# A change to a kernel

A Trainium2 kernel in raw Bass. Each change is traced through the code before it is run; then its result is given, and at the end why.

## The inputs

From the reference program:

~~~python
D_MODEL = 1024
BATCH = 1
SEQ = 256
DEPTH = 1
N_MEM = 256
D_MIX = D_MODEL
HEAD_DIM = 64
NSA_HEADS = 8
NSA_KV_HEADS = 2
NSA_WIDTH = NSA_HEADS * HEAD_DIM
NSA_KV_WIDTH = NSA_KV_HEADS * HEAD_DIM
CONV_WIDTH = D_MIX - NSA_WIDTH
CONV_K = 3
CMP_LEN = 32
CMP_STRIDE = 16
CMP_HIDDEN = 256
SEL_LEN = 64
N_SEL = 16
WINDOW = 512
Q_BLK = 128
ROPE_THETA = 10000.0
XATTN_HEADS = 4
XATTN_HEAD_DIM = D_MODEL // XATTN_HEADS
N_EXPERTS = 32
TOP_K = 4
D_FF = D_MODEL
SWIGLU_LIMIT = 7.0
SWIGLU_ALPHA = 1.702
MOE_BLK = 128
RMS_EPS = 1e-5
NEG_INF = -1e30
FORCED = 1e30
IN_SIZES = (NSA_WIDTH, NSA_KV_WIDTH, NSA_KV_WIDTH, NSA_KV_WIDTH, NSA_KV_WIDTH, NSA_KV_WIDTH, NSA_KV_WIDTH, 3 * NSA_HEADS, CONV_WIDTH, CONV_WIDTH, CONV_WIDTH)
IN_COLS = NSA_WIDTH + 6 * NSA_KV_WIDTH + 3 * NSA_HEADS + 3 * CONV_WIDTH
kernel_name = 'hymba_nsa_shortconv_moe_block'
~~~

The reference program's inputs, by name, type and shape:

~~~text
x: float32 [1, 256, 1024]
mem: float32 [1, 256, 1024]
positions: int32 [1, 256]
g_mix_norm: float32 [1, 1024]
w_mix_in: float32 [1, 1024, 2840]
cmp_pos_k: float32 [1, 32, 64]
cmp_pos_v: float32 [1, 32, 64]
cmp_w1_k: float32 [1, 2048, 256]
cmp_b1_k: float32 [1, 256]
cmp_w2_k: float32 [1, 256, 64]
cmp_w1_v: float32 [1, 2048, 256]
cmp_b1_v: float32 [1, 256]
cmp_w2_v: float32 [1, 256, 64]
conv_w: float32 [1, 3, 512]
g_nsa_out: float32 [1, 512]
g_conv_out: float32 [1, 512]
w_mix_out: float32 [1, 1024, 1024]
g_xattn_norm: float32 [1, 1024]
g_mem_norm: float32 [1, 1024]
w_xq: float32 [1, 1024, 1024]
w_xkv: float32 [1, 1024, 2048]
w_xo: float32 [1, 1024, 1024]
g_moe_norm: float32 [1, 1024]
w_router: float32 [1, 1024, 32]
b_router: float32 [1, 32]
w_gate_up: float32 [1, 32, 1024, 2048]
b_gate_up: float32 [1, 32, 2048]
w_down: float32 [1, 32, 1024, 1024]
b_down: float32 [1, 32, 1024]
g_final: float32 [1024]
~~~

## The kernel

This version passes the check below. Parts that the changes do not touch are left out, as marked.

~~~python
import math
import numpy as np
import concourse.bass as bass
from concourse import mybir
from contextlib import ExitStack
F32 = mybir.dt.float32
F32R = mybir.dt.float32r
BF16 = mybir.dt.bfloat16
I32 = mybir.dt.int32
ALU = mybir.AluOpType
ACT = mybir.ActivationFunctionType
AX = mybir.AxisListType.X
P = 128
BANK = 512
D = 1024
S = 256
T = S // P
KC = D // P
HD = 64
G, J = 2, 4
# ... lines 21 to 24 left out
NCMP, CSTR, CLEN, CHID = 15, 16, 32, 256
MC = CLEN * HD // P
XH, XD = 4, 256
E = 32
FF = 1024
LIM, ALPHA = 7.0, 1.702
SLOTS = 64
ROUNDS = S // SLOTS
RING = 11
# ... lines 34 to 42 left out
R_MIX, R_XA, R_MEM, R_MOE, R_NSA, R_CNV, R_B1, R_CW, R_POS, R_END, R_XG = 0, 8, 16, 24, 32, 36, 40, 44, 56, 88, 88
def links(eng, default):
    count = {}
    def link(ins, sem=None):
        sem = default if sem is None else sem
        key = id(sem)
        count[key] = count.get(key, 0) + 1
        ins.then_inc(sem, 1)
        eng.wait_ge(sem, count[key])
    return link
def trunk(nc, x, mem, positions, g_mix_norm, w_mix_in, cmp_pos_k, cmp_pos_v, cmp_w1_k, cmp_b1_k,
# ... lines 54 to 57 left out
    with ctx:
# ... lines 59 to 71 left out
        XM = sb("XM", [P, 4096])
        MK = sb("MK", [P, 2048 + SMALL])
        convT = sb("convT", [P, CC, S])
        A = sb("A", [P, 8192])
        H = sb("H", [P, T, D])
        XMT = sb("XMT", [P, 4096])
        QK = sb("QK", [P, 4096])
        for part, whole in ((QK_p, QK), (R_p, R), (XM_p, XM), (MK_p, MK), (convT_p, convT), (A_p, A), (H_p, H), (XMT_p, XMT)):
            assert nc.lookup_mloc(part).addr == nc.lookup_mloc(whole).addr
        XS_p, MV_p = XM_p[:, 0:2048], XM_p[:, 2048:4096]
        XS = XM[:, 0:2048].rearrange("p (t n) -> p t n", t=T)
        KT = XM[:, 2048:4096].rearrange("p (k n) -> p k n", k=KC)
        mkf = MK[:, 0:2048]
# ... lines 85 to 88 left out
        ROW_AT = [(R, R_p, kc * ROWC) for kc in range(6)] + [(R, R_p, 22528), (A, A_p, ROWB * ROWC)]
# ... lines 90 to 113 left out
        prm = sb("prm", [P, R_END + KC])
        ones = sb("ones", [P, 1])
        eps = sb("eps", [P, 1])
        ss = sb("ss", [P, 4])
        rst = sb("rst", [P, 4])
# ... lines 119 to 125 left out
        QA, KA = QK[:, 0:2048], QK[:, 2048:4096]
# ... lines 127 to 132 left out
        qT = QA[:, 1024:2048].rearrange("p (j n) -> p j n", j=J)
# ... lines 134 to 179 left out
        UNITS_X, UNITS_V, UNITS, UNITS_O = 3 * KC, 5 * KC, 7 * KC, 9 * KC
# ... lines 181 to 212 left out
        U_FIRST = 2
        U_AT = {0: 6, 1: 3, 2: 5, 3: 4, 4: 4, 5: 4, 6: 4}
        U_AHEAD = 5
        KV_AFTER = {0: 0, 2: 2, 4: 4, 6: 6}
# ... lines 217 to 221 left out
        h_hi = XMT_p[:, 0:2048].rearrange("p (k n) -> p k n", k=KC)
        h_lo = XMT_p[:, 2048:4096].rearrange("p (k n) -> p k n", k=KC)
# ... lines 224 to 230 stand in the diff
        b_raw = convT[:].rearrange("p c n -> p (c n)")[:, 0:BD]
        b_dense = XMT[:, 2048:2048 + 3 * BD // 2].bitcast(BF16).rearrange("p (k n) -> p k n", k=3)
        b_prt = A[0:96, 4096:4096 + BW // 2].bitcast(BF16)
        gcl, ucl, sgm, hmf, orow = (A[:, 5632 + 512 * i:6144 + 512 * i] for i in range(5))
# ... lines 235 to 241 stand in the diff
        xgT = cvf[:, 0:512].rearrange("p (m n) -> p m n", m=KC)
        selT = cvf[:, 512:768]
        selx = cvf[:, 768:896].rearrange("p (t n) -> p t n", t=T)
# ... lines 245 to 249 left out
        bdiff = cvf[0:96, 896:960]
        bsel = cvf[0:96, 960:992].bitcast(BF16)
        lead = cvf[0:96, 992:992 + E]
        rtf = A[:, 7680:8192]
        rank = rtf[:, 0:SLOTS]
        lg = rtf[:, 64:128].rearrange("p (t e) -> p t e", t=T)
        gt = rtf[:, 128:192].rearrange("p (t e) -> p t e", t=T)
        eq = rtf[:, 192:256].rearrange("p (t e) -> p t e", t=T)
        cum = rtf[:, 256:320].rearrange("p (t e) -> p t e", t=T)
        gex = rtf[:, 320:384].rearrange("p (t e) -> p t e", t=T)
        top = rtf[:, 384:400].rearrange("p (t e) -> p t e", t=T)
        need, gsum, gneg = rtf[:, 400:402], rtf[:, 402:404], rtf[:, 404:406]
# ... lines 262 to 267 stand in the diff
        flg = sb("flg", [1, ROUNDS], I32)
        tri = cvf[:, 256:384]
# ... lines 270 to 276 left out
        ps = ctx.enter_context(nc.psum_tensor("ps", [P, 8 * BANK], F32))
        def bank(i, n=1):
            return ps[:, i * BANK:(i + n) * BANK]
        G_BANK, U_BANK, O_BANK, X_BANK, Y_BANK = 0, 1, 2, 3, 4
# ... lines 281 to 291 left out
        ld_bias, act_part = sem("ld_bias"), sem("act_part")
# ... lines 293 to 295 left out
        pool_moe = sem("pool_moe")
# ... lines 297 to 319 left out
        pe_two, dve_two, act_two = sem("pe_two"), sem("dve_two"), sem("act_two")
        act_sp, dve_sp = sem("act_sp"), sem("dve_sp")
        act_rt, dve_rt = sem("act_rt"), sem("dve_rt")
        pe_s2, dve_m2, act_e2, dve_sum2 = sem("pe_s2"), sem("dve_m2"), sem("act_e2"), sem("dve_sum2")
        pe_xo, dve_h2 = sem("pe_xo"), sem("dve_h2")
        pe_lg, dve_ng, act_gx, dve_g, pe_cnt, dve_flg = (sem("pe_lg"), sem("dve_ng"), sem("act_gx"), sem("dve_g"),
                                                        sem("pe_cnt"), sem("dve_flg"))
        arrived = [sem(f"arrived{i}") for i in range(RING)]
        freed = sem("freed")
        m_selx, m_selg, m_bsel, m_gath, m_xg = sem("m_selx"), sem("m_selg"), sem("m_bsel"), sem("m_gath"), sem("m_xg")
# ... lines 330 to 332 left out
        m_y, m_xr, m_xT = sem("m_y"), sem("m_xr"), sem("m_xT")
# ... lines 334 to 345 left out
        CNV_GROUP = [(0, 2), (0, 2), (1, 3), (1, 3), (1, 3), (2, 3), (2, 3), (2, 3)]
        TWO = {x: n + 1 for n, x in enumerate([
# ... lines 348 to 353 stand in the diff
        A_EXP, B_EXP = E - 2, E - 1
        G_EXP = A_EXP - 2 * RING
# ... lines 356 to 363 left out
        def ring_slot(k, j):
            return fill_no(k, j) % RING
# ... lines 366 to 374 left out
        with nc.Block() as block:
            @block.sync
            def _(sp):
# ... lines 378 to 422 left out
                def fill(e, j, slot):
                    if j < GU_FILLS:
                        src = w_gate_up[0, e, j * 2 * P:(j + 1) * 2 * P, :].rearrange("o (p c) n -> p (o c n)", c=2)
                    else:
                        f = (j - GU_FILLS) * 4 * P
                        src = w_down[0, e, f:f + 4 * P, :].rearrange("o (p c) n -> p (o c n)", c=4)
                    return sp.dma_start(ring[slot], src)
                def fill_half(n, h):
                    k, j = STREAM[n]
                    c = slice(h, h + 1) if j < GU_FILLS else slice(2 * h, 2 * h + 2)
                    if j < GU_FILLS:
                        src = w_gate_up[0, k:k + 1, j * 2 * P:(j + 1) * 2 * P, :].rearrange("o (p c) n -> p (o c) n", c=2)
                    else:
                        f = (j - GU_FILLS) * 4 * P
                        src = w_down[0, k:k + 1, f:f + 4 * P, :].rearrange("o (p c) n -> p (o c) n", c=4)
# ... lines 438 to 440 left out
                for n, (k, j) in enumerate(STREAM):
                    if n == FILLS * G_EXP + 2:
                        sp.wait_ge(dve_flg, 1)
                        more = sp.value_load(flg[0:1, 1:2], min_val=0, max_val=1)
                        with sp.If(more > 0):
                            with sp.Fori(0, ROUNDS - 1) as r:
                                on = sp.value_load(flg[0:1, bass.ds(r + 1, 1)], min_val=0, max_val=1)
                                with sp.If(on > 0):
                                    with sp.Fori(0, E) as e:
                                        for i in range(FILLS):
                                            sp.wait_ge(g_freed, r * (E * FILLS) + e * FILLS + i + 1)
# ... lines 452 to 457 stand in the diff
                    if n == 5:
                        sp.wait_ge(pe_s2, T)
# ... lines 460 to 474 stand in the diff
                        for h in range(2):
# ... lines 476 to 481 stand in the diff
                        fill_half(n, 0)
# ... lines 483 to 503 left out
            def _(pool):
# ... lines 505 to 544 left out
                link(nc.gpsimd.iota(iot.rearrange("p (s n) -> p s n", s=2), pattern=[[0, 2], [1, SLOTS]], base=0,
                                    channel_multiplier=0, allow_small_or_imprecise_dtypes=True), pool_moe)
# ... lines 547 to 552 left out
                link(nc.gpsimd.iota(rank, pattern=[[1, SLOTS]], base=1, channel_multiplier=0,
                                    allow_small_or_imprecise_dtypes=True), pool_moe)
                link(nc.gpsimd.iota(koff, pattern=[[-SLOTS, ROUNDS]], base=-1, channel_multiplier=0,
                                    allow_small_or_imprecise_dtypes=True), pool_moe)
# ... lines 557 to 562 stand in the diff
                def root(t, src, junk):
                    link(nc.scalar.activation(junk, src, ACT.Square, accum_out=ss[:, t:t + 1]))
                    return nc.scalar.activation(rst[:, t:t + 1], ss[:, t:t + 1], ACT.Sqrt, bias=eps[:], scale=1.0 / D)
# ... lines 566 to 568 left out
                def x_high(b):
# ... lines 570 to 572 left out
                    for a in range(2):
                        c = 2 * b + a
                        nc.scalar.activation(x_hi[:, c, :], bank(3 + 4 * (b % 2))[:, a * S:(a + 1) * S], ACT.Copy,
                                             scale=gmx[:, c:c + 1]).then_inc(act_xhi, 1)
                def row_high(kc):
# ... lines 578 to 580 left out
                    base, _, at = ROW_AT[kc]
# ... lines 582 to 693 left out
                def kv_out(i):
                    q, t = i // T, i % T
                    act.wait_ge(pe_unit, (q + 4) * KC)
                    dst = MV if q < 2 else k_rows
                    nc.scalar.activation(dst[:, t, (q % 2) * BANK:(q % 2 + 1) * BANK], bank(UNIT_BANKS[3 + q][t]), ACT.Copy,
                                         scale=rst[:, 2 + t:3 + t]).then_inc(act_kv, 1)
# ... lines 700 to 737 left out
                def o_high(t):
                    act.wait_ge(pe_pv, t + 1)
                    o = bank(7 if t == 0 else 3).rearrange("p (j n) -> p j n", j=J)
                    for j in range(J):
                        nc.scalar.activation(mix_hi[0][:, j, t * P:(t + 1) * P], o[:, j, :], ACT.Copy,
                                             scale=prm[:, R_NSA + j:R_NSA + j + 1]).then_inc(act_thi, 1)
# ... lines 744 to 749 left out
                for n in range(T * J):
# ... lines 751 to 754 left out
                        pt_out(n - 1)
# ... lines 756 to 761 stand in the diff
                            hidden_exp()
# ... lines 763 to 765 left out
                    if n == 3:
# ... lines 767 to 773 stand in the diff
                        weight_high(i)
                        i += 1
                act.wait_ge(pe_ss, 1)
                nc.scalar.activation(gsr[:, 0:2], bank(3)[:, 0:2], ACT.Sqrt, bias=eps[:], scale=1.0 / CONVW).then_inc(act_sst, 1)
# ... lines 778 to 785 left out
                nc.scalar.activation(gsr[:, 2:4], bank(2)[:, 0:2], ACT.Sqrt, bias=eps[:], scale=1.0 / NSA).then_inc(act_sst, 1)
                def second(what, t, b, dst, scale=None):
                    act.wait_ge(pe_two, TWO[what, t])
                    nc.scalar.activation(dst, bank(b), ACT.Copy, scale=1.0 if scale is None else scale).then_inc(act_two, 1)
                def split_high(what, t, dst):
# ... lines 791 to 802 stand in the diff
                    unit_high(u)
                for t in range(T):
                    act.wait_ge(dve_h1, T + t + 1)
                    root(t, H[:, t, :], sq_junk[t]).then_inc(act_rt, 1)
# ... lines 807 to 810 left out
                act.wait_ge(dve_rt, 1)
# ... lines 812 to 823 left out
                def pv_second(t):
                    act.wait_ge(pe_two, TWO["pv", t])
                    act.wait_ge(dve_sum2, t + 1)
                    for h in (2, 3):
                        ins = nc.scalar.activation(XS[:, t, h * XD:(h + 1) * XD], bank(4 * t + 3)[:, (h - 2) * XD:(h - 1) * XD],
# ... lines 829 to 845 left out
                nc.scalar.copy(b_dense[:, 2, :], b_raw).then_inc(act_part, 1)
                pv_second(1)
                for u in range(UNITS_O + 6, UNITS_O + 8):
                    unit_high(u)
# ... lines 850 to 870 stand in the diff
                    act.wait_ge(freed, FILLS * (k + 1))
                    nc.scalar.copy(orow, bank(O_BANK)).then_inc(m_o, 1)
# ... lines 873 to 876 left out
                with act.If(more > 0):
                    with act.Fori(0, ROUNDS - 1) as r:
                        on = act.value_load(flg[0:1, bass.ds(r + 1, 1)], min_val=0, max_val=1)
                        with act.If(on > 0):
                            with act.Fori(0, E) as e:
                                act.wait_ge(g_gath, r * (2 * E) + e * 2 + 1)
                                nc.scalar.copy(hmf, bank(X_BANK)).then_inc(g_sg, 1)
                                act.wait_ge(g_gcl, r * E + e + 1)
                                nc.scalar.activation(sgm, gcl, ACT.Sigmoid, scale=ALPHA).then_inc(g_sg, 1)
                                act.wait_ge(g_tr, r * E + e + 1)
                                nc.scalar.copy(hmf, bank(O_BANK)).then_inc(g_hT, 1)
                                act.wait_ge(g_freed, r * (E * FILLS) + e * FILLS + FILLS + SPARE)
                                nc.scalar.copy(orow, bank(O_BANK)).then_inc(g_o, 1)
                for k in range(G_EXP, A_EXP):
# ... lines 891 to 897 stand in the diff
                act.wait_ge(m_gcl, B_EXP + 1)
                nc.scalar.activation(sgm, gcl, ACT.Sigmoid, scale=ALPHA).then_inc(m_sg, 1)
                link(nc.scalar.activation(rst[:, 2:3], eps[:], ACT.Sqrt))
                act.wait_ge(m_tr, B_EXP + 1)
                nc.scalar.copy(sgm, bank(X_BANK)).then_inc(m_hT, 1)
                act.wait_ge(freed, DN_A)
                nc.scalar.copy(orow, bank(O_BANK)).then_inc(m_o, 1)
                act.wait_ge(freed, FILLS * E)
                nc.scalar.copy(orow_b, bank(U_BANK)).then_inc(m_o, 1)
# ... lines 907 to 912 left out
            def _(dve):
# ... lines 914 to 931 left out
                def unit_low(u):
                    dve.wait_ge(act_uhi, u + 1)
                    if UNITS <= u < UNITS_O:
                        V.scalar_tensor_tensor(low(u), raw(u), prm[:, R_XA + u % KC:R_XA + u % KC + 1], high(u),
                                               ALU.mult, ALU.subtract).then_inc(dve_ulo, 1)
                    else:
                        V.tensor_tensor(low(u), raw(u), high(u), ALU.subtract).then_inc(dve_ulo, 1)
# ... lines 939 to 1192 left out
                for u in range(UNITS, UNITS + 2):
                    unit_low(u)
                o_low(1)
                for u in range(UNITS + 2, UNITS + 4):
# ... lines 1197 to 1207 stand in the diff
                def reciprocal_root(t, i):
                    dve.wait_ge(act_rt, T * i + t + 1)
                    link(V.reciprocal(rst[:, t:t + 1], rst[:, t:t + 1]), dve_rt)
                def first_half(x, t):
                    return x[:, t, 0:4, :].rearrange("p c n -> p (c n)")
                def split_low(what, t, high, low):
                    for h in range(2):
                        dve.wait_ge(act_sp, SPLIT[what, t] + h + 1)
# ... lines 1216 to 1248 left out
                def pv_first(t):
# ... lines 1250 to 1253 left out
                    V.tensor_tensor(XS[:, t, 0:BANK].rearrange("p (h n) -> p h n", h=2),
                                    bank(4 * t + 2).rearrange("p (h n) -> p h n", h=2),
                                    csm[:, XH * t:XH * t + 2].unsqueeze(2).to_broadcast([P, 2, XD]), ALU.mult
                                    ).then_inc(dve_two, 1)
                first("pT", 0, 0, P2T[:, 0, 0:2].rearrange("p h m n -> p (h m n)"))
                max2(1)
                for u in range(UNITS_O, UNITS_O + 3):
                    unit_low(u)
                pv_first(0)
                first("pT", 1, 4, P2T[:, 1, 0:2].rearrange("p h m n -> p (h m n)"))
# ... lines 1264 to 1284 stand in the diff
                    link(V.tensor_scalar(eq[:, t, :], lg[:, t, :], fourth, None, ALU.is_equal))
                    V.tensor_tensor_scan(cum[:, t, :], eq[:, t, :], zer, -4.0, ALU.add, ALU.add)
                    link(V.tensor_reduce(need[:, t:t + 1], gt[:, t, :], AX, ALU.add, negate=True))
                    link(V.scalar_tensor_tensor(eq[:, t, :], cum[:, t, :], need[:, t:t + 1], eq[:, t, :], ALU.is_le, ALU.mult))
                    link(V.tensor_tensor(gt[:, t, :], gt[:, t, :], eq[:, t, :], ALU.add), dve_g)
                    link(V.tensor_scalar(gneg[:, t:t + 1], top[:, t, 0:1], -1.0, None, ALU.mult), dve_ng)
                token_rows(0, 0)
# ... lines 1292 to 1307 stand in the diff
                                         koff.unsqueeze(2).to_broadcast([P, ROUNDS, E]), ALU.add))
                def build_selx(dst, c):
# ... lines 1310 to 1312 left out
                def build_selg(dst, c, e):
                    for t in range(T):
                        yield V.tensor_scalar(dst[:, t, :], iot, keys[:, t, c], gtab[:, t, e], ALU.is_equal, ALU.mult)
                def xg_out(dst):
                    return V.tensor_tensor(dst, bank(U_BANK).rearrange("p (m n) -> p m n", m=KC),
# ... lines 1318 to 1338 stand in the diff
                    link(ins, m_selg)
                dve.wait_ge(pe_cnt, T + 1)
# ... lines 1341 to 1344 left out
                def expert(k):
# ... lines 1346 to 1350 left out
                    V.scalar_tensor_tensor(ucl, ucl, 1.0, gcl, ALU.add, ALU.mult).then_inc(m_swi, 1)
                    dve.wait_ge(m_swi, 2 * k + 2)
# ... lines 1353 to 1359 stand in the diff
                    if k + 2 < E:
                        for ins in build_selx(selx, col(k + 2)):
                            ins.then_inc(m_selx, 1)
                    if k + 1 < E:
                        for ins in build_selg(selg, col(k + 1), col(k + 1)):
                            ins.then_inc(m_selg, 1)
                        dve.wait_ge(m_bias, k + 1)
                        V.tensor_scalar(bsel, bdiff, float(k + 1), None, ALU.is_equal).then_inc(m_bsel, 1)
# ... lines 1368 to 1402 left out
                def swiglu(k):
# ... lines 1404 to 1407 left out
                    V.scalar_tensor_tensor(ucl, ucl, 1.0, gcl, ALU.add, ALU.mult).then_inc(m_swi, 1)
                    dve.wait_ge(m_swi, 2 * k + 2)
                    dve.wait_ge(m_sg, k + 1)
# ... lines 1411 to 1417 stand in the diff
                dve.wait_ge(m_sgT, A_EXP + 1)
                V.tensor_copy(selT, bank(G_BANK)[:, 0:S]).then_inc(m_sTc, 1)
                for ins in build_selg(selg, col(B_EXP), col(B_EXP)):
                    ins.then_inc(m_selg, 1)
                dve.wait_ge(freed, GU_B)
                swiglu(B_EXP)
                dve.wait_ge(m_sgT, B_EXP + 1)
# ... lines 1425 to 1434 left out
            def _(pe):
                mm = nc.tensor.matmul
                def tr(dst, src):
                    k = src.shape[0]
                    return nc.tensor.transpose(dst, src, ident[0:k, 0:k])
                def keep_warm(n, b=0):
                    for _ in range(n):
                        mm(bank(b)[:, 0:P], ident[:], ident[:], start=True, stop=True)
# ... lines 1443 to 1736 left out
                def eight_transposes(what, t, src):
                    for c in range(KC):
                        last = tr(bank(4 * t + c // 4)[:, (c % 4) * P:(c % 4 + 1) * P], src[:, c * P:(c + 1) * P])
                    last.then_inc(pe_two, 1)
                def ready(what, t):
                    pe.wait_ge(dve_two, EVICT[what, t])
                    pe.wait_ge(act_two, EVICT[what, t])
# ... lines 1744 to 1753 left out
                def half_rows(t, n, chunks=range(KC)):
                    for c in chunks:
# ... lines 1756 to 1762 stand in the diff
                            last.then_inc(pe_unit, 1)
                    return last
# ... lines 1765 to 1770 left out
                query_rows(0, 1).then_inc(pe_two, 1)
# ... lines 1772 to 1794 left out
                def pv2(t):
# ... lines 1796 to 1800 left out
                    last.then_inc(pe_two, 1)
# ... lines 1802 to 1807 left out
                half_rows(0, 0, range(4))
                ready("pv", 1)
# ... lines 1810 to 1853 stand in the diff
                            last = mm(bank(X_BANK)[s * SLOTS:(s + 1) * SLOTS, :], sel[:, t, :], H[:, t, s * BANK:(s + 1) * BANK],
                                      start=(t == 0), stop=(t == 1), skip_group_check=True)
                    return last
                def gather_transposes():
                    rows = hmf.rearrange("p (a n c) -> p a c n", a=2, c=2)
                    for a in range(2):
# ... lines 1860 to 1869 stand in the diff
                        for b, at in ((G_BANK, 0), (U_BANK, FF)):
# ... lines 1871 to 1893 left out
                def scatter(t, selT=selT, orow=orow):
                    for s in range(2):
# ... lines 1896 to 1907 stand in the diff
                    scatter(0)
                    scatter(1).then_inc(m_y, 1)
                def expert(k):
                    pe.wait_ge(m_bsel, k + 1)
# ... lines 1912 to 1920 stand in the diff
                        pe.wait_ge(m_selx, T * (k + 2))
                        gather(selx).then_inc(m_gath, 1)
                    if k == 0:
                        pe.wait_ge(dve_flg, 1)
                    elif k != G_EXP:
                        if k == 1:
# ... lines 1927 to 1933 stand in the diff
                    h_transposes().then_inc(m_tr, 1)
# ... lines 1935 to 1937 left out
                    bias(O_BANK, 2 * FF, bsel).then_inc(m_bias, 1)
                    for i in range(FILLS - GU_FILLS):
                        j = GU_FILLS + i
                        pe.wait_ge(arrived[ring_slot(k, j)], ring_at(k, j))
# ... lines 1942 to 1950 left out
                with pe.If(more > 0):
# ... lines 1952 to 1979 left out
                    mm(bank(G_BANK)[:, 0:P], ident[:], ident[:], start=True, stop=True).then_inc(g_done, 1)
# ... lines 1981 to 1983 left out
                def gate_up_all(k):
# ... lines 1985 to 1991 stand in the diff
                        gate_up(j, xgT, ring[ring_slot(k, j)]).then_inc(freed, 1)
                def down_ready(k, i):
                    j = GU_FILLS + i
                    pe.wait_ge(arrived[ring_slot(k, j)], ring_at(k, j))
                    return ring[ring_slot(k, j)]
# ... lines 1997 to 2003 stand in the diff
                h_transposes().then_inc(m_tr, 1)
# ... lines 2005 to 2007 left out
                bias(O_BANK, 2 * FF, bsel).then_inc(m_bias, 1)
                gate_up_all(B_EXP)
                down(0, down_ready(A_EXP, 0)).then_inc(freed, 1)
                pe.wait_ge(m_h, B_EXP + 1)
                h_transposes(X_BANK).then_inc(m_tr, 1)
# ... lines 2013 to 2048 left out
~~~

## The check

Each version is built for the chip and then run in the instruction-level simulator with its race detector on. The run must end, and the outputs must be finite and agree with the reference within bounds. A version can fail by a data race, a semaphore race, a deadlock, NaN or inf, wrong values, a read of memory that it has not written, or a refusal by the build. The simulator fills memory that was never written with NaN and refuses most reads of bytes that still belong to an earlier tile.

## Change 1, to the kernel above

~~~diff
--- before.py
+++ after.py
@@ -224,7 +224,7 @@
         sq_junk = [QK[:, 2048 + t * D:2048 + (t + 1) * D] for t in range(T)]
         P2T = xtf.rearrange("p (t h m n) -> p t h m n", t=T, h=XH, m=2)
         R_slot = [R[:, f * 4096:(f + 1) * 4096] for f in range(6)]
-        ring = [R_slot[0], R_slot[2], R_slot[1], R_slot[3], A[:, 0:4096], XM[:, :], R_slot[4], QK[:, :], R_slot[5], XMT[:, :],
+        ring = [R_slot[0], R_slot[2], R_slot[3], R_slot[1], A[:, 0:4096], XM[:, :], R_slot[4], QK[:, :], R_slot[5], XMT[:, :],
                 MK[:, MOE_KEEP:MOE_KEEP + 4096]]
         BW = 2 * FF + D
         BD = BW // 4
@@ -235,7 +235,7 @@
         hTm = hmf.rearrange("p (c n) -> p c n", c=4)
         hT_b, selT_b, orow_b = sgm.rearrange("p (c n) -> p c n", c=4), gcl[:, 0:S], hmf
         junk = [A[:, 6144:7168], A[:, 6144:7168]]
-        h2T = A[:, 5632:7680].rearrange("p (k n) -> p k n", k=KC)
+        h2T = XMT[:, 0:2048].rearrange("p (k n) -> p k n", k=KC)
         h2_junk = convT[:].rearrange("p c n -> p (c n)")[:, 384:896].bitcast(BF16)
         early_junk = convT[:].rearrange("p c n -> p (c n)")
         cvf = convT[:].rearrange("p c n -> p (c n)")
@@ -262,6 +262,8 @@
         koff = rtf[:, 408:408 + ROUNDS]
         zer = rtf[:, 416:448]
         b_late = rtf[:, 448:448 + E]
+        lgp = mkf[:, 320:448]
+        rsum = mkf[:, 448:448 + E]
         w_late = cvf[:, 0:KC * E].rearrange("p (k e) -> p k e", k=KC)
         cmx = mkf[0:1, 704:705]
         token = mkf[0:1, 705:705 + SPARE + 1]
@@ -348,6 +350,7 @@
             ("h1T", 0), ("h1T", 1), ("q", 0), ("qT", 0), ("q", 1), ("qT", 1), ("pT", 0), ("pv", 0),
             ("pT", 1), ("oT", 0), ("pv", 1), ("oT", 1), ("h2T", 0), ("h2T", 1), ("h2T", 2)])}
         EVICT = {x: n + 1 for n, x in enumerate(x for x in TWO if x[0] not in ("h1T", "oT"))}
+        EARLY, LATE = 1, 0
         SPLIT = {("h1T", 0): 0, ("h1T", 1): 2, ("oT", 0): 4, ("oT", 1): 6}
         def chunked(w):
             return w.rearrange("(k p) n -> p k n", p=P)
@@ -452,6 +455,8 @@
                                             fill(bass.ds(e, 1), i, spare_slot(i)).then_inc(g_arr[i % SPARE], 16)
                             sp.wait_ge(g_done, 1)
                     if n == 2:
+                        sp.wait_ge(pe_two, TWO["qT", 0])
+                    if n == 3:
                         sp.wait_ge(pe_two, TWO["q", 1])
                         sp.dma_start(b_raw[:, 0:BANK], b_gate_up[0].rearrange("e (q n) -> (e q) n", q=4)).then_inc(ld_bias, 16)
                         sp.dma_start(b_raw[:, BANK:BD], b_down[0].rearrange("e (q n) -> (e q) n", q=4)).then_inc(ld_bias, 16)
@@ -460,15 +465,16 @@
                         fill_half(5, 1)
                         sp.wait_ge(act_part, 2)
                         for part in range(3):
-                            rows = b_prt[part * E:(part + 1) * E, :]
-                            sp.dma_start(rows[:, 0:2 * FF].rearrange("e (q n) -> e q n", q=4), b_dense[:, part, 0:BANK]).then_inc(ld_bias, 16)
-                            sp.dma_start(rows[:, 2 * FF:BW].rearrange("e (q n) -> e q n", q=4), b_dense[:, part, BANK:BD]).then_inc(ld_bias, 16)
+                            sp.dma_start(b_prt[part * E:(part + 1) * E, :].rearrange("e (q n) -> e q n", q=4), b_dense[:, part, :]
+                                         ).then_inc(ld_bias, 16)
+                        sp.wait_ge(pool_moe, 2)
+                        sp.wait_ge(dve_two, EVICT["pv", 1])
+                        sp.wait_ge(act_two, EVICT["pv", 1])
+                        fill(slice(1, 2), 4, ring_slot(1, 4)).then_inc(arrived[ring_slot(1, 4)], 16)
                         sp.wait_ge(pe_two, TWO["oT", 1])
                         fill_half(5, 0)
-                        sp.wait_ge(ld_bias, 16 * (2 + 6))
+                        sp.wait_ge(ld_bias, 16 * (2 + 3))
                         fill_half(9, 1)
-                        sp.wait_ge(pool_moe, 11)
-                        fill(slice(1, 2), 4, ring_slot(1, 4)).then_inc(arrived[ring_slot(1, 4)], 16)
                         for h in range(2):
                             sp.wait_ge(pe_unit, UNITS + 4 * (h + 1))
                             fill_half(6, h)
@@ -476,6 +482,7 @@
                             sp.wait_ge(pe_xo, 3 + h)
                             fill_half(7, h)
                             fill_half(8, h)
+                        sp.wait_ge(pe_lg, 3)
                         fill_half(9, 0)
                     if n in (RING, RING + GU_FILLS):
                         sp.wait_ge(pe_xo, 5 if n == RING else 6)
@@ -557,6 +564,10 @@
                 link(nc.gpsimd.memset(tri, 0.0))
                 link(nc.gpsimd.affine_select(out=tri, in_=tri, compare_op=ALU.is_ge, fill=1.0, base=0,
                                              pattern=[[-1, P]], channel_multiplier=1), pool_moe)
+                link(nc.gpsimd.memset(rsum, 0.0))
+                for j in range(4):
+                    link(nc.gpsimd.affine_select(out=rsum, in_=rsum, compare_op=ALU.not_equal, fill=1.0, base=-E * j,
+                                                 pattern=[[-1, E]], channel_multiplier=1), pool_moe)
             @block.scalar
             def _(act):
                 link = links(act, act_seq)
@@ -756,6 +767,8 @@
                     if n == 1:
                         hidden_out()
                     if n == 4:
+                        kv_out(KV_AFTER[n])
+                        kv_out(KV_AFTER[n] + 1)
                         o_high(0)
                     for i_u in range(U_AT.get(n, 0)):
                         if n == 1 and i_u == 1:
@@ -767,7 +780,7 @@
                         cmp_out()
                     if n == 6:
                         o_square(0)
-                    if n in KV_AFTER:
+                    if n in KV_AFTER and n != 4:
                         kv_out(KV_AFTER[n])
                         kv_out(KV_AFTER[n] + 1)
                     for _ in MIX_AT.get(n, []):
@@ -791,12 +804,6 @@
                     act.wait_ge(pe_two, TWO[what, t])
                     for h in range(2):
                         nc.scalar.copy(dst[:, 4 * h:4 * h + 4, :], bank(4 * t + h).rearrange("p (c n) -> p c n", c=4)).then_inc(act_sp, 1)
-                def second_gain(what, t, row):
-                    act.wait_ge(pe_two, TWO[what, t])
-                    for c in range(4, KC):
-                        ins = nc.scalar.activation(h2T[:, c, t * P:(t + 1) * P], bank(4 * t + 1)[:, (c - 4) * P:(c - 3) * P],
-                                                   ACT.Copy, scale=prm[:, row + c:row + c + 1])
-                    ins.then_inc(act_two, 1)
                 def last_half(x, t):
                     return x[:, t, 4:8, :].rearrange("p c n -> p (c n)")
                 for u in range(UNITS + 4, UNITS + 8):
@@ -850,21 +857,20 @@
                 split_high("oT", 1, o_hi[1])
                 for u in range(UNITS_O + 8, UNITS_O + 16):
                     unit_high(u)
-                for t in range(T):
-                    act.wait_ge(dve_h2, 3 + t)
-                    root(t, H[:, t, :], h2_junk).then_inc(act_rt, 1)
-                    if t == 0:
-                        second_gain("h2T", t, R_MOE)
-                for t in range(T):
-                    act.wait_ge(dve_ng, t + 1)
+                act.wait_ge(dve_h2, 3)
+                root(EARLY, H[:, EARLY, :], h2_junk).then_inc(act_rt, 1)
+                act.wait_ge(pe_lg, 1)
+                nc.scalar.copy(lgp, bank(6)[:, 0:P]).then_inc(act_rt, 1)
+                act.wait_ge(dve_h2, 4)
+                root(LATE, H[:, LATE, :], junk[0]).then_inc(act_rt, 1)
+                for i, t in enumerate((EARLY, LATE)):
+                    act.wait_ge(dve_ng, i + 1)
                     nc.scalar.activation(gex[:, t, :], lg[:, t, :], ACT.Exp, bias=gneg[:, t:t + 1]).then_inc(act_gx, 1)
-                act.wait_ge(m_gath, 1)
-                nc.scalar.copy(hmf, bank(X_BANK)).then_inc(m_xr, 1)
                 def expert(k):
                     act.wait_ge(m_gcl, k + 1)
                     nc.scalar.activation(sgm, gcl, ACT.Sigmoid, scale=ALPHA).then_inc(m_sg, 1)
                     if k + 1 < E:
-                        act.wait_ge(m_gath, k + 2)
+                        act.wait_ge(m_gath, k + 1)
                         nc.scalar.copy(hmf, bank(X_BANK)).then_inc(m_xr, 1)
                     act.wait_ge(m_tr, k + 1)
                     nc.scalar.copy(hmf, bank(O_BANK)).then_inc(m_hT, 1)
@@ -891,7 +897,7 @@
                     expert(k)
                 act.wait_ge(m_gcl, A_EXP + 1)
                 nc.scalar.activation(sgm, gcl, ACT.Sigmoid, scale=ALPHA).then_inc(m_sg, 1)
-                act.wait_ge(m_gath, B_EXP + 1)
+                act.wait_ge(m_gath, B_EXP)
                 nc.scalar.copy(hmf, bank(X_BANK)).then_inc(m_xr, 1)
                 act.wait_ge(m_tr, A_EXP + 1)
                 nc.scalar.copy(hmf, bank(O_BANK)).then_inc(m_hT, 1)
@@ -1197,11 +1203,9 @@
                     unit_low(u)
                 dve.wait_ge(act_sst, 2)
                 link(V.reciprocal(gsr[:, 2:4], gsr[:, 2:4]))
-                def gain_rows(what, t, row, n):
-                    dve.wait_ge(pe_two, TWO[what, t + n])
-                    V.tensor_tensor(h2T[:, 4 * n:4 * n + 4, t * P:(t + 1) * P], bank(4 * t + n).rearrange("p (c n) -> p c n", c=4),
-                                    prm[:, row + 4 * n:row + 4 * n + 4].unsqueeze(2).to_broadcast([P, 4, P]), ALU.mult
-                                    ).then_inc(dve_two, 1)
+                def gain_rows(t, n):
+                    return V.tensor_tensor(h2T[:, 4 * n:4 * n + 4, t * P:(t + 1) * P], bank(4 * t + n).rearrange("p (c n) -> p c n", c=4),
+                                           prm[:, R_MOE + 4 * n:R_MOE + 4 * n + 4].unsqueeze(2).to_broadcast([P, 4, P]), ALU.mult)
                 def first(what, t, b, dst):
                     dve.wait_ge(pe_two, TWO[what, t])
                     V.tensor_copy(dst, bank(b)).then_inc(dve_two, 1)
@@ -1264,21 +1268,18 @@
                 unit_low(UNITS_O + 3)
                 split_low("oT", 0, o_hi[0], o_lo[0])
                 pv_first(1)
-                for u in range(UNITS_O + 4, UNITS_O + 6):
+                for u in range(UNITS_O + 4, UNITS_O + 8):
                     unit_low(u)
                 split_low("oT", 1, o_hi[1], o_lo[1])
-                for u in range(UNITS_O + 6, UNITS_O + 8):
-                    unit_low(u)
                 def token_rows(t, n):
                     if (t, n) == (1, 0):
                         dve.wait_ge(pe_unit, UNITS + KC)
                     else:
-                        dve.wait_ge(pe_xo, 1 + n + 2 * t)
+                        dve.wait_ge(pe_xo, {(0, 0): 1, (1, 1): 2, (0, 1): 4}[t, n])
                     hn = H[:, t, n * BANK:(n + 1) * BANK]
                     link(V.tensor_tensor(hn, hn, bank(4 * t + 2 + n), ALU.add), dve_h2)
-                def top_four(t):
-                    dve.wait_ge(pe_lg, t + 1)
-                    link(V.scalar_tensor_tensor(lg[:, t, :], bank(4 * t + 2)[:, 0:E], rst[:, t:t + 1], b_late, ALU.mult, ALU.add))
+                def top_four(t, logits):
+                    link(V.scalar_tensor_tensor(lg[:, t, :], logits, rst[:, t:t + 1], b_late, ALU.mult, ALU.add))
                     link(V.max(top[:, t, :], lg[:, t, :]))
                     fourth = top[:, t, 3:4]
                     V.tensor_scalar(gt[:, t, :], lg[:, t, :], fourth, None, ALU.is_gt)
@@ -1292,16 +1293,30 @@
                 for u in range(UNITS_O + 8, UNITS_O + 16):
                     unit_low(u)
                 token_rows(1, 0)
+                token_rows(1, 1)
+                dve.wait_ge(pe_two, TWO["h2T", 0])
+                gain_rows(EARLY, 0)
+                gain_rows(EARLY, 1).then_inc(dve_two, 1)
+                dve.wait_ge(pe_two, TWO["h2T", 1])
+                gain_rows(LATE, 0).then_inc(dve_two, 1)
+                dve.wait_ge(act_rt, T + 1)
+                link(V.reciprocal(rst[:, EARLY:EARLY + 1], rst[:, EARLY:EARLY + 1]), dve_rt)
+                dve.wait_ge(pool_moe, 15)
+                dve.wait_ge(pe_lg, 2)
+                top_four(EARLY, bank(6)[:, P:P + E])
+                def places(t, n):
+                    dve.wait_ge(pe_cnt, n)
+                    link(V.scalar_tensor_tensor(cum[:, t, :], bank(3 + 4 * t)[:, 0:E], 1.0, gt[:, t, :], ALU.add, ALU.mult))
+                    link(V.tensor_scalar(selx[:, t, :], rank, cum[:, t, 0:1], rst[:, t:t + 1], ALU.is_equal, ALU.mult), m_selx)
                 token_rows(0, 1)
-                gain_rows("h2T", 0, R_MOE, 0)
-                reciprocal_root(0, 1)
-                gain_rows("h2T", 1, R_MOE, 0)
-                token_rows(1, 1)
-                gain_rows("h2T", 1, R_MOE, 1)
-                dve.wait_ge(pool_moe, 11)
-                top_four(0)
-                reciprocal_root(1, 1)
-                top_four(1)
+                places(EARLY, 1)
+                dve.wait_ge(pe_two, TWO["h2T", 2])
+                gain_rows(LATE, 1).then_inc(dve_two, 1)
+                dve.wait_ge(act_rt, T + 3)
+                link(V.reciprocal(rst[:, LATE:LATE + 1], rst[:, LATE:LATE + 1]), dve_rt)
+                dve.wait_ge(pe_lg, 3)
+                top_four(LATE, bank(2)[:, 0:E])
+                places(LATE, 2)
                 def make_keys(t):
                     link(V.tensor_tensor(keys[:, t, 0:ROW].rearrange("p (r e) -> p r e", r=ROUNDS),
                                          cum[:, t, :].unsqueeze(1).to_broadcast([P, ROUNDS, E]),
@@ -1318,21 +1333,20 @@
                                            prm[:, R_XG:R_XG + KC].unsqueeze(2).to_broadcast([P, KC, SLOTS]), ALU.mult)
                 def col(e):
                     return slice(e, e + 1)
-                for t in range(T):
-                    dve.wait_ge(pe_cnt, t + 1)
-                    link(V.scalar_tensor_tensor(cum[:, t, :], bank(3 + 4 * t)[:, 0:E], 1.0, gt[:, t, :], ALU.add, ALU.mult))
-                    link(V.tensor_scalar(selx[:, t, :], rank, cum[:, t, 0:1], rst[:, t:t + 1], ALU.is_equal, ALU.mult), m_selx)
-                make_keys(0)
-                make_keys(1)
+                link(V.tensor_scalar(bsel, bdiff, 0.0, None, ALU.is_equal), m_bsel)
+                make_keys(EARLY)
+                for a in range(2):
+                    dve.wait_ge(m_xT, a + 1)
+                    c = slice(4 * a, 4 * a + 4)
+                    link(V.tensor_tensor(xgT[:, c, :], bank(6 + a)[:, 0:4 * SLOTS].rearrange("p (m n) -> p m n", m=4),
+                                         prm[:, R_XG + 4 * a:R_XG + 4 * a + 4].unsqueeze(2).to_broadcast([P, 4, SLOTS]), ALU.mult), m_xg)
+                make_keys(LATE)
                 dve.wait_ge(act_gx, 2)
                 link(V.tensor_tensor(gex, gex, gt, ALU.mult))
                 link(V.tensor_reduce(gsum, gex, AX, ALU.add))
                 link(V.reciprocal(gsum, gsum))
                 for t in range(T):
                     link(V.tensor_scalar(gtab[:, t, :], gex[:, t, :], gsum[:, t:t + 1], None, ALU.mult))
-                link(V.tensor_scalar(bsel, bdiff, 0.0, None, ALU.is_equal), m_bsel)
-                dve.wait_ge(m_xT, 1)
-                link(xg_out(xgT), m_xg)
                 for ins in build_selx(selx, col(1)):
                     link(ins, m_selx)
                 for ins in build_selg(selg, col(0), col(0)):
@@ -1353,7 +1367,7 @@
                     dve.wait_ge(m_sg, k + 1)
                     V.tensor_tensor(ucl, ucl, sgm, ALU.mult).then_inc(m_h, 1)
                     if k + 1 < E:
-                        dve.wait_ge(m_xT, k + 2)
+                        dve.wait_ge(m_xT, k + 3)
                         xg_out(xgT).then_inc(m_xg, 1)
                     dve.wait_ge(m_sgT, k + 1)
                     V.tensor_copy(selT, bank(G_BANK)[:, 0:S]).then_inc(m_sTc, 1)
@@ -1411,7 +1425,7 @@
                     V.tensor_tensor(ucl, ucl, sgm, ALU.mult).then_inc(m_h, 1)
                 dve.wait_ge(freed, GU_A)
                 swiglu(A_EXP)
-                dve.wait_ge(m_xT, B_EXP + 1)
+                dve.wait_ge(m_xT, B_EXP + 2)
                 xg_out(xgT).then_inc(m_xg, 1)
                 dve.wait_ge(m_bias, A_EXP + 1)
                 V.tensor_scalar(bsel, bdiff, float(B_EXP), None, ALU.is_equal).then_inc(m_bsel, 1)
@@ -1756,7 +1770,7 @@
                         u = UNITS_O + n * KC + c
                         if c % 4 == 0:
                             pe.wait_ge(dve_sp, SPLIT["oT", t] + c // 4 + 1)
-                        if t == 0:
+                        if t == n:
                             pe.wait_ge(dve_ulo, u + 1)
                         last = split_mm(bank(4 * t + 2 + n), o_hi[t][:, c, :], o_lo[t][:, c, :], high(u), low(u), c)
                         if (t, n) == (1, 0):
@@ -1810,44 +1824,62 @@
                 eight_transposes("oT", 1, XS[:, 1, :])
                 half_rows(0, 0, range(4, KC)).then_inc(pe_xo, 1)
                 half_rows(1, 0)
-                half_rows(0, 1).then_inc(pe_xo, 1)
+                half_rows(1, 1).then_inc(pe_xo, 1)
                 def router(t, chunks):
                     for kc in chunks:
                         last = mm(bank(4 * t + 2)[:, 0:E], h2T[:, kc, t * P:(t + 1) * P], w_late[:, kc, :],
                                   start=(kc == 0), stop=(kc == KC - 1))
                     return last
+                def router_parts(t):
+                    for kc in range(KC):
+                        j = kc % 4
+                        last = mm(bank(6)[j * E:(j + 1) * E, 0:P], w_late[:, kc, :], h2T[:, kc, t * P:(t + 1) * P],
+                                  start=(kc < 4), stop=(kc >= 4), skip_group_check=True)
+                    return last
                 def four_transposes(n, src):
                     for c in range(4 * n, 4 * n + 4):
-                        last = tr(bank(4 + n)[:, (c % 4) * P:(c % 4 + 1) * P], src[:, c * P:(c + 1) * P])
+                        last = tr(bank(n)[:, (c % 4) * P:(c % 4 + 1) * P], src[:, c * P:(c + 1) * P])
                     last.then_inc(pe_two, 1)
-                half_rows(1, 1, range(4)).then_inc(pe_xo, 1)
-                pe.wait_ge(dve_h2, 3)
-                eight_transposes("h2T", 0, H[:, 0, :])
-                four_transposes(0, H[:, 1, :])
-                half_rows(1, 1, range(4, KC)).then_inc(pe_xo, 1)
-                ready("h2T", 0)
-                pe.wait_ge(pool_moe, 11)
-                router(0, range(4))
                 def y_start(t, cols=range(2)):
                     for n in cols:
                         mm(bank(Y_BANK + 2 * t + n), ident[:], H[:, t, n * BANK:(n + 1) * BANK], start=True, stop=False,
                            skip_group_check=True)
+                half_rows(0, 1, range(2))
+                pe.wait_ge(dve_h2, 3)
+                eight_transposes("h2T", EARLY, H[:, EARLY, :])
+                half_rows(0, 1, range(2, 4)).then_inc(pe_xo, 1)
+                four_transposes(0, H[:, LATE, :])
+                pe.wait_ge(dve_two, EVICT["h2T", 0])
+                pe.wait_ge(pool_moe, 15)
+                router_parts(EARLY).then_inc(pe_lg, 1)
+                half_rows(0, 1, range(4, 6))
+                pe.wait_ge(act_rt, T + 2)
+                mm(bank(6)[:, P:P + E], lgp, rsum, start=True, stop=True, skip_group_check=True).then_inc(pe_lg, 1)
+                half_rows(0, 1, range(6, KC)).then_inc(pe_xo, 1)
+                pe.wait_ge(dve_two, EVICT["h2T", 1])
+                router(LATE, range(4))
+                pe.wait_ge(dve_g, 1)
+                mm(bank(7)[:, 0:E], tri, gt[:, EARLY, :], start=True, stop=True).then_inc(pe_cnt, 1)
                 pe.wait_ge(dve_h2, 4)
-                four_transposes(1, H[:, 1, :])
-                router(0, range(4, KC)).then_inc(pe_lg, 1)
-                pe.wait_ge(dve_two, EVICT["h2T", 1])
-                router(1, range(4))
+                four_transposes(1, H[:, LATE, :])
+                y_start(LATE, range(1))
                 pe.wait_ge(dve_two, EVICT["h2T", 2])
-                router(1, range(4, KC)).then_inc(pe_lg, 1)
-                y_start(0)
-                pe.wait_ge(dve_g, 1)
-                mm(bank(3)[:, 0:E], tri, gt[:, 0, :], start=True, stop=True).then_inc(pe_cnt, 1)
-                mm(bank(7)[:, 0:E], ones[:, 0:1].to_broadcast([P, P]), gt[:, 0, :], start=True, stop=False)
+                router(LATE, range(4, KC)).then_inc(pe_lg, 1)
+                def first_gather(t, chunks):
+                    for m in chunks:
+                        at = (m % 2) * BANK + (m // 4) * 2 * P + (m // 2) % 2
+                        last = mm(bank(6 + m // 4)[:, m % 4 * SLOTS:(m % 4 + 1) * SLOTS], H[:, t, at:at + 2 * P - 1:2], selx[:, t, :],
+                                  start=(t == EARLY and m % 4 == 0), stop=(t == LATE), skip_group_check=True)
+                    return last
+                pe.wait_ge(m_selx, 1)
+                first_gather(EARLY, range(KC))
+                mm(bank(3)[:, 0:E], ones[:, 0:1].to_broadcast([P, P]), gt[:, EARLY, :], start=True, stop=False)
                 pe.wait_ge(dve_g, 2)
-                mm(bank(7)[:, 0:E], tri, gt[:, 1, :], start=False, stop=True).then_inc(pe_cnt, 1)
+                mm(bank(3)[:, 0:E], tri, gt[:, LATE, :], start=False, stop=True).then_inc(pe_cnt, 1)
                 for t in range(T):
                     last = mm(bank(2)[0:1, E:2 * E], ones[:, 0:1], gt[:, t, :], start=(t == 0), stop=(t == 1))
                 last.then_inc(pe_cnt, 1)
+                y_start(LATE, range(1, 2))
                 def gather(sel):
                     for t in range(T):
                         for s in range(2):
@@ -1860,10 +1892,14 @@
                         for c in range(2):
                             last = tr(bank(U_BANK)[:, (2 * a + c) * P:(2 * a + c + 1) * P], rows[:, a, c, :])
                     return last
+                quarters = b_prt.rearrange("p (q n) -> p q n", q=4)
                 def bias(b, at, which):
                     for s in range(2):
-                        last = mm(bank(b)[s * SLOTS:(s + 1) * SLOTS, :], which, b_prt[:, at + s * BANK:at + (s + 1) * BANK],
-                                  start=True, stop=False, skip_group_check=True)
+                        if at == 2 * FF:
+                            row = quarters[:, 2 * s:2 * s + 2, BANK:BD]
+                        else:
+                            row = quarters[:, 2 * (at // FF) + s, 0:BANK]
+                        last = mm(bank(b)[s * SLOTS:(s + 1) * SLOTS, :], which, row, start=True, stop=False, skip_group_check=True)
                     return last
                 def gate_up(j, xg, w, half=None):
                     for c in range(2):
@@ -1896,12 +1932,10 @@
                         last = mm(bank(Y_BANK + 2 * t + s), selT[s * SLOTS:(s + 1) * SLOTS, t * P:(t + 1) * P],
                                   orow[s * SLOTS:(s + 1) * SLOTS, :], start=False, stop=False, skip_group_check=True)
                     return last
-                keep_warm(2)
                 pe.wait_ge(m_selx, T)
-                gather(selx).then_inc(m_gath, 1)
-                pe.wait_ge(m_xr, 1)
-                gather_transposes().then_inc(m_xT, 1)
-                pe.wait_ge(ld_bias, 16 * (2 + 6))
+                first_gather(LATE, range(4)).then_inc(m_xT, 1)
+                first_gather(LATE, range(4, KC)).then_inc(m_xT, 1)
+                pe.wait_ge(ld_bias, 16 * (2 + 3))
                 def scatter_rows(k):
                     pe.wait_ge(m_o, k)
                     pe.wait_ge(m_sTc, k)
@@ -1912,9 +1946,12 @@
                     if k >= 1:
                         pe.wait_ge(m_sTc, k)
                     bias(G_BANK, 0, bsel)
-                    pe.wait_ge(m_xg, k + 1)
+                    if k >= 1:
+                        pe.wait_ge(m_xg, k + 2)
                     bias(U_BANK, FF, bsel)
                     for j in range(GU_FILLS):
+                        if k == 0 and j < 2:
+                            pe.wait_ge(m_xg, j + 1)
                         pe.wait_ge(arrived[ring_slot(k, j)], ring_at(k, j))
                         gate_up(j, xgT, ring[ring_slot(k, j)], pe_xo if (k, j) == (0, 0) else None).then_inc(freed, 1)
                     if k + 1 < E:
@@ -1927,7 +1964,7 @@
                             y_start(1)
                         scatter_rows(k)
                     if k + 1 < E:
-                        pe.wait_ge(m_xr, k + 2)
+                        pe.wait_ge(m_xr, k + 1)
                         pe.wait_ge(m_swi, 2 * k + 1)
                         gather_transposes().then_inc(m_xT, 1)
                     pe.wait_ge(m_h, k + 1)
@@ -1985,7 +2022,7 @@
                     pe.wait_ge(m_bsel, k + 1)
                     pe.wait_ge(m_sTc, k)
                     bias(G_BANK, 0, bsel)
-                    pe.wait_ge(m_xg, k + 1)
+                    pe.wait_ge(m_xg, k + 2)
                     bias(U_BANK, FF, bsel)
                     for j in range(GU_FILLS):
                         pe.wait_ge(arrived[ring_slot(k, j)], ring_at(k, j))
@@ -1997,7 +2034,7 @@
                 gate_up_all(A_EXP)
                 pe.wait_ge(m_selx, T * (B_EXP + 1))
                 gather(selx).then_inc(m_gath, 1)
-                pe.wait_ge(m_xr, B_EXP + 1)
+                pe.wait_ge(m_xr, B_EXP)
                 pe.wait_ge(m_swi, 2 * A_EXP + 1)
                 gather_transposes().then_inc(m_xT, 1)
                 pe.wait_ge(m_h, A_EXP + 1)
~~~

### Trace

1. Hunks in order.
- ring: slots 2 and 3 swap (R_slot[3], R_slot[1]).
- h2T moves from A[:, 5632:7680] to XMT[:, 0:2048].
- New lgp = mkf[:, 320:448], rsum = mkf[:, 448:480]; EARLY=1, LATE=0.
- sp: n==2 waits for ("qT",0); bias loads move to n==3.
- sp n==5: three bias DMAs instead of six; fill of slot ring_slot(1,4) moves up behind pool_moe 2, dve_two and act_two "pv",1; ld_bias 80; pe_lg 3 before fill_half(9,0).
- pool: memset rsum, four affine_selects on pool_moe.
- act: kv_out before o_high(0) at n==4; second_gain and the first hmf copy removed; root(1), lgp copy, root(0); m_gath waits lowered.
- dve: gain_rows, token_rows, top_four reordered; places; xgT in halves from banks 6, 7; m_xT waits raised.
- pe: t==n wait, router_parts, rsum matmul, first_gather, quarters in bias, m_xg, m_xr recounted.

2. pool_moe: does 15 arrive? The old waits were 11, with the tri select last. Four increments give 15. PE and DVE both wait for 15 before w_late, rsum and b_late. rsum[p,e] is 1 where p − 32j − e = 0, which sums four partial quadrants.

3. The early fill. With RING 11 and FILLS 6 (DMAs j=0..5), (1,4) is fill 10, slot MK[:, MOE_KEEP:...]. The wait dropped from pool_moe 11 to 2. MOE_KEEP is left out; cmx at 704 and token at 705 suggest lgp and rsum (320:480) lie below it. Which pool instructions make counts 1 and 2, and what 3 to 11 touch in MK, is partly left out. The printed ones write iot (mkf[:, 576:704], in MK), rank and koff (A) and tri (convT). MK readers of attention are covered by the two "pv",1 evictions, which follow pe_two "pv",1. Open only on unseen lines.

4. Does mkf[320:480] still hold live data when pool writes rsum? The pool's waits before its MoE block are left out. No printed reader conflicts.

5. Ring swap. Slot 2 (R_slot[3]) fills after ("qT",0), slot 3 (R_slot[1]) after ("q",1). Which query units live in each is left out. b_raw loads keep their old wait.

6. h2T in XMT[:, 0:2048]. It overlays h_hi, last read by the query matmuls. DVE first writes it after pe_two ("h2T",0), far later in PE order; matmuls complete in order per the Trainium skill, "TensorE: Matmul & The Clock Gate". Whether o_hi or o_lo sit there is left out. Slot 9 is XMT: fill_half(9,1) writes 2048:4096; fill_half(9,0) waits pe_lg 3, raised by the last router matmul reading h2T. Closed for the DMA.

7. dve_h2 order: (0,0)=1, (1,0)=2, (1,1)=3, (0,1)=4. pe_xo: earlier 1 on half (0,0), 2 on (1,1), 3 after (0,1) chunks 2..3, 4 after chunks 6..7. The map {1,2,4} matches. sp's `3 + h` frees n=1 weights for chunks 0..3, then 4..7, both tiles done. `t == n` waits at (0,0) and (1,1), the first users of each unit set.

8. pe_two and dve_two: ("h2T",0) is tile 1 into banks 4,5; ("h2T",1) bank 0; ("h2T",2) bank 1. gain_rows(1,n) reads 4+n, gain_rows(0,n) reads n. Each makes one dve_two increment per entry. four_transposes(0, H[:,0]) needs dve_h2 1, covered by 3; the second waits for 4. Banks 0,1,4,5 were read for "oT" by ACT and DVE before dve_sp, which half_rows awaited.

9. Bank 6. token_rows(1,0) read it before dve_h2 2. router_parts writes after wait 3, one quadrant per j, start on kc 0..3, accumulate on 4..7. ACT copies after pe_lg 1; act_rt runs 3 (root 1), 4 (lgp), 5 (root 0). PE waits T+2=4, writes columns 128:160 from lgp[128,128] and rsum[128,32]. DVE reads after pe_lg 2. first_gather(EARLY) writes after m_selx 1, which follows top_four(1) through links. The output at partition 96 is a column tile at a permitted position.

10. Banks 7, 3, 2. tri matmul into bank 7 follows dve_g 1; places(1,1) reads 7 after pe_cnt 1, linked before m_selx 1, which gates first_gather. Bank 3 gets half (0,1), is read by token_rows(0,1), and the ones matmul follows dve_h2 4. places(0,2) reads it after pe_cnt 2. Bank 2: router(LATE) starts after dve_h2 3; top_four(0) reads after pe_lg 3; the count matmul follows dve_g 2. Tile 0 now ranks after tile 1, consistently.

11. rst. DVE reciprocals wait act_rt 3 and 5, both linked. The top_four(1) write of lg precedes ACT's Exp via dve_ng 1. root(LATE) writes junk[0] = A[6144:7168] (ucl, sgm); earlier users there are left out. DVE's ucl write follows act_rt 5. ss[:,0] and ss[:,1] were last read before DVE waits on act_rt 2.

12. first_gather. m=0: at 0; m=1: 512; m=2: 1; m=4: 256; m=7: 769, ending 1023. This equals gather_transposes: k=2a+c covers columns a·256+c step 2, halves s. start only at m=0 and 4 clears each bank; m=1..3 overwrite on clear bits, tile 0 accumulates, as the Trainium skill "PSUM — Partial Sum Buffer" allows. No start lands in banks 6,7 between the passes: y_start(LATE) uses 4,5, read earlier by gain_rows. DVE reads bank 6 after m_xT 1 while PE writes 7. y_start(1) at k==1 follows the m_xg waits.

13. xgT is cvf[0:512], over w_late and tri. Written after m_xT 1, which follows every router and tri matmul. h2_junk (384:896) was written by root(1) before act_rt 3; selx (768:896) is written after that wait.

14. Counters. m_xT: 2 before the loop; expert k raises k+3, DVE waits k+3; last B_EXP+2 = 33. m_xg: 2, then k+2 for expert k≥1. m_gath, m_xr: k+1; last B_EXP=31. gate_up's j=0 reads chunks 0 and 2 and waits half 0; j=1 reads chunks 4 and 6 and waits both. The old m_xg wait before bias(U) at k=0 is gone; bank 1 and bank 0 were read by gain_rows ahead of linked m_bsel 1. gather into bank 3 at k=0 follows m_selx 4.

15. Bias. b_prt row e becomes four quarters of 768: 512 gate_up, 256 down. at=0: quarter s; at=FF: quarter 2+s; down half s: quarters 2s, 2s+1, columns 512:768, giving 512 elements as a [96,2,256] operand. Count 2+3 DMAs = 80. The round path uses the same function.

16. Deadlock? sp waits pe_lg 3; PE reaches it without slot 9. DVE top_four(1) needs pe_lg 2, which needs act_rt 4, needing pe_lg 1 only. token_rows(0,1) needs pe_xo 4, issued before dve_g 1 wait. kv_out at n==4 moved ahead of o_high(0); its bank dependencies are left out.

17. No printed line yields a fault. The riskiest new accesses are first_gather into banks 6,7, closed by `pe.wait_ge(m_selx, 1)`, and h2T under slot 9, closed by `sp.wait_ge(pe_lg, 3)`. Residual risk is a race on the early MK fill or ring swap. The forecast is a pass.

Verdict before the run: it passes the check (chance of passing: 66 in 100).

### Result

The version passed the check. It also gave the right result on a Trainium2 chip.

## Why change 1 passed

A near version failed with a data race:

~~~text
PsumBankConflict: PSUM bank conflict (core 0): DVE READ(ps) and the earlier PE WRITE(ps) both use PSUM bank 6, partitions 0-31, and nothing orders them: the earlier instruction is PE instruction #1175 and engine DVE is only synchronized with PE instructions through #1171.
Prior Instruction I-4623 :  PE Matmult out=[dt.float32@ps_set+3520:[[4096, 128], [1, 64]]] in=[dt.float32@convT_set+768:[[1024, 128], [1, 64]], dt.float32@H_set+769:[[2048, 128], [2, 128]]] start_tensor_calc=False stop_tensor_calc=True tile_size=(128, 128) tile_position=(0, 0)  update:S[m_xT]++1
[cut]
~~~

From that version to this one:

~~~diff
--- before.py
+++ after.py
@@ -1339,5 +1339,5 @@
                     dve.wait_ge(m_xT, a + 1)
                     c = slice(4 * a, 4 * a + 4)
-                    link(V.tensor_tensor(xgT[:, c, :], bank(6)[:, 4 * a * SLOTS:4 * (a + 1) * SLOTS].rearrange("p (m n) -> p m n", m=4),
+                    link(V.tensor_tensor(xgT[:, c, :], bank(6 + a)[:, 0:4 * SLOTS].rearrange("p (m n) -> p m n", m=4),
                                          prm[:, R_XG + 4 * a:R_XG + 4 * a + 4].unsqueeze(2).to_broadcast([P, 4, SLOTS]), ALU.mult), m_xg)
                 make_keys(LATE)
@@ -1869,6 +1869,6 @@
                     for m in chunks:
                         at = (m % 2) * BANK + (m // 4) * 2 * P + (m // 2) % 2
-                        last = mm(bank(6)[:, m * SLOTS:(m + 1) * SLOTS], H[:, t, at:at + 2 * P - 1:2], selx[:, t, :],
-                                  start=(t == EARLY), stop=(t == LATE), skip_group_check=True)
+                        last = mm(bank(6 + m // 4)[:, m % 4 * SLOTS:(m % 4 + 1) * SLOTS], H[:, t, at:at + 2 * P - 1:2], selx[:, t, :],
+                                  start=(t == EARLY and m % 4 == 0), stop=(t == LATE), skip_group_check=True)
                     return last
                 pe.wait_ge(m_selx, 1)
~~~

The tightest place is the first gather, which DVE reads in halves while PE still writes. The rule is from the Trainium skill, "PSUM — Partial Sum Buffer": two engines may not touch one bank × quadrant unordered, even at disjoint columns. The message agrees.

The near version put all eight chunks in `bank(6)`. The named write is chunk m=7: 3520 = 6·512 + 7·64, `H_set+769` is its `at`, and it raises `m_xT`. The DVE read is cut from the message; it is likely the a=0 `xgT` multiply, which waits only `dve.wait_ge(m_xT, a + 1)` = 1. That covers PE through #1171, four before #1175, which fits m=3. Chunks 4..7 then write the bank being read.

Here `bank(6 + m // 4)` sends chunks 4..7 to bank 7, and DVE reads `bank(6 + a)`. Bank 6 is complete at `m_xT` 1, bank 7 at 2.

`start=(t == EARLY and m % 4 == 0)` also matters: by that page each start clears the whole bank's written-bits on the quadrants it writes, here all four. The near version's start on every chunk would make the LATE pass overwrite chunks 0..6. This version gave the right result on the chip.

The trace in hindsight. Step 12 decided it: "DVE reads bank 6 after m_xT 1 while PE writes 7", plus one start per bank. Step 17 named first_gather but cited `pe.wait_ge(m_selx, 1)`; the near version's fault is closed by the bank split. Left-out lines or guesses carried step 3 (fill 10, MOE_KEEP, attention's MK readers), step 6 (h_hi's last reader, the bytes of `fill_half(9, 1)`), step 8 (the "oT" bank reads), step 11 (last reads of ss), step 14 (gate_up's chunks) and step 15 (the round path). The pass settles, for the race detector, the doubts on the early MK fill, rsum, the ring swap, junk[0] and the moved kv_out.

To carry over. When a PSUM result is read out in halves while TensorE still writes the second half, check that the halves lie in different banks (or quadrants), since disjoint columns of one bank are not enough. When several accumulation groups are open at once in a bank × quadrant, check that only the first matmul issued there carries start.
